# A change to a kernel

A Trainium2 kernel in Tile for eight cores. Each change is traced through the code before it is run; then its result is given, and at the end why.

## The inputs

From the reference program:

~~~python
D_MODEL = 1024
BATCH = 1
SEQ = 512
DEPTH = 1
SSM_EXPAND = 2
SSM_D_INNER = SSM_EXPAND * D_MODEL
SSM_HEAD_DIM = 64
SSM_N_HEADS = SSM_D_INNER // SSM_HEAD_DIM
SSM_N_GROUPS = 8
SSM_D_STATE = 128
SSM_CHUNK = 128
SSM_CONV_DIM = SSM_D_INNER + 2 * SSM_N_GROUPS * SSM_D_STATE
GDN_HEAD_K = 128
GDN_HEAD_V = 128
GDN_N_QK_HEADS = D_MODEL // GDN_HEAD_K
GDN_N_V_HEADS = 2 * GDN_N_QK_HEADS
GDN_KEY_DIM = GDN_N_QK_HEADS * GDN_HEAD_K
GDN_VAL_DIM = GDN_N_V_HEADS * GDN_HEAD_V
GDN_CHUNK = 64
GDN_CONV_DIM = 2 * GDN_KEY_DIM + GDN_VAL_DIM
CONV_K = 4
MLP_HIDDEN = 4 * D_MODEL
EPS = 1e-6
IN_SPLIT_SIZES = (SSM_D_INNER, SSM_CONV_DIM, SSM_N_HEADS, GDN_CONV_DIM, GDN_VAL_DIM,
                  GDN_N_V_HEADS, GDN_N_V_HEADS, D_MODEL, D_MODEL)
IN_PROJ_DIM = sum(IN_SPLIT_SIZES)
kernel_name = "hybrid_ssd_gdn_sandwich_adaln_block"
_first_inputs = setup_float32
_narrow_inputs = setup_float32
~~~

The reference program's inputs, by name, type and shape, before any split over the cores:

~~~text
x: bfloat16 [1, 512, 1024]
c: bfloat16 [1, 1024]
w_ada: bfloat16 [1, 1024, 6144]
b_ada: bfloat16 [1, 6144]
norm_mix_pre: bfloat16 [1, 1024]
norm_mix_post: bfloat16 [1, 1024]
w_in: bfloat16 [1, 1024, 14400]
ssm_conv_w: bfloat16 [1, 4, 4096]
ssm_conv_b: bfloat16 [1, 4096]
ssm_dt_bias: bfloat16 [1, 32]
ssm_A_log: bfloat16 [1, 32]
ssm_D: bfloat16 [1, 32]
ssm_norm_w: bfloat16 [1, 2048]
gdn_conv_w: bfloat16 [1, 4, 4096]
gdn_dt_bias: bfloat16 [1, 16]
gdn_A_log: bfloat16 [1, 16]
gdn_norm_w: bfloat16 [1, 128]
w_ssm_up: bfloat16 [1, 2048, 1024]
w_gdn_up: bfloat16 [1, 2048, 1024]
w_out: bfloat16 [1, 1024, 1024]
norm_mlp_pre: bfloat16 [1, 1024]
norm_mlp_post: bfloat16 [1, 1024]
w_mlp_up: bfloat16 [1, 1024, 4096]
w_mlp_down: bfloat16 [1, 4096, 1024]
~~~

## The kernel

This version passes the check below. Parts that the changes do not touch are left out, as marked.

~~~python
import numpy as np
import ml_dtypes
import concourse.bass as bass
from concourse import mybir
BF = mybir.dt.bfloat16
F32 = mybir.dt.float32
U8 = mybir.dt.uint8
ACT = mybir.ActivationFunctionType
ALU = mybir.AluOpType
GROUPS = [list(range(8))]
EPS = 1e-6
S8 = ("core_a", "core_b", "hbm")
O_Z, O_X, O_B, O_C, O_DT = 0, 2048, 4096, 5120, 6144
O_Q, O_K, O_V, O_ZG, O_BG, O_AG, O_GS, O_GG = 6176, 7200, 8224, 10272, 12320, 12336, 12352, 13376
def input_shard_spec():
    return {
        "ssm_dt_bias": (None, S8), "ssm_A_log": (None, S8), "ssm_D": (None, S8),
        "gdn_dt_bias": (None, S8), "gdn_A_log": (None, S8), "ssm_norm_w": (None, S8),
        "w_mlp_up": (None, None, S8), "w_mlp_down": (None, S8, None),
    }
def _consts():
    i = np.arange(128)
    k, s = i[:, None], i[None, :]
    ident = (k == s)
    upper = (k <= s)
    lower = (k > s)
    ones = np.ones((128, 128))
# ... lines 28 to 34 left out
    cb = np.concatenate([m.astype(np.float32) for m in (ident, upper, lower, ones, nstrict)] + [em.reshape(128, 1024)], 1)
# ... lines 36 to 41 left out
    pair = ((k % 64) == (s % 64)).astype(np.float32)
# ... lines 43 to 47 left out
def kernel(tc, ins, outs):
    nc = tc.nc
    V, A, P, T = nc.vector, nc.scalar, nc.gpsimd, nc.tensor
    PW = nc.gpsimd
# ... lines 52 to 58 left out
    with tc.sbuf_pool(name="ar", bufs=1) as AR, tc.sbuf_pool(name="w", bufs=1) as W, tc.sbuf_pool(name="sm", bufs=2) as SM, \
            tc.psum_pool(name="pa", bufs=4) as PA, tc.psum_pool(name="pb", bufs=4) as PB:
        S0 = 68 * 1024 + 256
        def at(off_kb, shape, dt, name):
            return AR.tile(shape, dt, name=name, offset=int(off_kb * 1024))
        def sat(off_kb, shape, dt, name):
            return AR.tile(shape, dt, name=name, offset=S0 + int(off_kb * 1024))
        def psa(dt=F32, n=512):
            return PA.tile([128, n], dt, name="psa", tag="psa")
        def psb(dt=F32, n=512):
            return PB.tile([128, n], dt, name="psb", tag="psb")
        ctiny = W.tile([128, 8], F32, name="ctiny")
# ... lines 71 to 73 left out
        c_eps, c_one, c_mh = ctiny[:, 0:1], ctiny[:, 1:2], ctiny[:, 2:6]
        xt = [at(12 + 2 * t, [128, 1024], BF, f"xt{t}") for t in range(4)]
        cT = W.tile([128, 8], BF, name="cT")
        wada = at(0, [128, 8, 3, 256], BF, "wada")
        bT = W.tile([128, 3, 2], BF, name="bT")
        mpre = W.tile([128, 8], BF, name="mpre")
        pida = nc.scalar.partition_id()
        def ada_load(j):
            nc.sync.dma_start(out=wada[:, :, j, :],
                              in_=ins["w_ada"][0][:, bass.ds(pid * 256 + j * 2048, 256)].rearrange("(k p) c -> p k c", p=128))
        def bada_load(j):
            nc.scalar.dma_start(out=bT[:, j, :], in_=ins["b_ada"][0, bass.ds(pida * 256 + j * 2048, 256)].rearrange("(h p) -> p h", p=128))
# ... lines 86 to 88 left out
        cb = W.tile([128, cb_np.shape[1]], BF, name="cb")
# ... lines 90 to 94 left out
        cf = W.tile([128, cf_np.shape[1]], F32, name="cf")
        ident, upper, lower, ones, nstrict = [cb[:, i * 128:(i + 1) * 128] for i in range(5)]
        em = cb[:, 640:1664].rearrange("p (i h m) -> p i h m", i=4, h=2)
        identf, pair = cf[:, 0:128], cf[:, 128:256]
        half = cf[:, 256:512].rearrange("p (h m) -> p h m", h=2)
        crow = W.tile([128, 128], BF, name="crow")
        rows = W.tile([128, 128], BF, name="rows")
        V.memset(crow[:], 0.0)
        P.memset(rows[:], 0.0)
        R_SCW, R_GCW, R_SCB = 0, 16, 32
        R_MPOST, R_LPRE, R_LPOST, R_SNW, R_GNW = 0, 8, 16, 24, 26
        scw, gcw = ins["ssm_conv_w"][0], ins["gdn_conv_w"][0]
        def two(src, n):
            return src.rearrange("t (b c) -> t b c", b=2)[:, :, bass.ds(pidg * n, n)]
        for r, n, src in (
# ... lines 110 to 115 left out
            nc.gpsimd.dma_start(out=crow[r:r + n, :], in_=src)
        def conv_row(ti):
            return (R_SCW if ti < 4 else R_GCW) + ((ti % 4) // 2) * 8 + ti % 2
        vec = W.tile([128, 16], BF, name="vec")
# ... lines 120 to 122 left out
        def wload(name, n, off, o):
            t = at(o, [128, 8, n], BF, name)
            nc.sync.dma_start(out=t[:], in_=win[:, bass.ds(pid * n + off, n)].rearrange("(k p) c -> p k c", p=128))
            return t
# ... lines 127 to 132 left out
        mk = W.tile([128, 14, 128], U8, name="mk")
# ... lines 134 to 142 left out
        wgs = wload("wgs", 128, O_GS, 56)
        wgg = wload("wgg", 128, O_GG, 58)
# ... lines 145 to 148 left out
        for r, n, src in (
                (R_GNW, 1, ins["gdn_norm_w"][0:1, :]),
                (R_SNW, 2, ins["ssm_norm_w"][0].rearrange("(a c) -> a c", c=128)),
                (R_MPOST, 8, ins["norm_mix_post"][0].rearrange("(a c) -> a c", c=128)),
                (R_LPRE, 8, ins["norm_mlp_pre"][0].rearrange("(a c) -> a c", c=128)),
                (R_LPOST, 8, ins["norm_mlp_post"][0].rearrange("(a c) -> a c", c=128))):
            nc.sync.dma_start(out=rows[r:r + n, :], in_=src)
        wguB = W.tile([128, 8, 1024], BF, name="wguB")
        wguA = at(0, [128, 8, 1024], BF, "wguA")
        def wgu_load(t, q):
            for hf in range(2):
                nc.sync.dma_start(out=t[:, hf * 4:hf * 4 + 4, :], in_=ins["w_gdn_up"][0, q * 1024 + hf * 512:q * 1024 + hf * 512 + 512, :].rearrange("(k p) c -> p k c", p=128))
        wgu_load(wguB, 1)
        wguk = [wguA[:, k, :] for k in range(8)] + [wguB[:, k, :] for k in range(8)]
        def exchange(dst, src, **kw):
            with tc.collective(replica_groups=GROUPS, shared_outs=[dst], sems=1) as cc:
                (recv,) = cc.sems
                inc = cc.remote_dma_broadcast_einops(dst, src, remote_sem=recv, **kw)
                cc.wait_inc(recv, inc, acquire=[dst])
        with tc.manual_schedule(engines={mybir.EngineType.PE, mybir.EngineType.Activation, mybir.EngineType.DVE}):
            cs = SM.tile([128, 8], F32, name="cs")
# ... lines 170 to 172 left out
            cact = SM.tile([128, 8], BF, name="cact")
            V.tensor_mul(cact[:], cs[:], cT[:])
            def mod_part(j0, n, name):
                ps = psb(F32, 8)
                for j in range(j0, j0 + n):
                    for hf in range(2):
                        c_ = (j - j0) * 2 + hf
                        for k in range(8):
                            T.matmul(ps[:, c_:c_ + 1], wada[:, k, j, hf * 128:hf * 128 + 128], cact[:, k:k + 1], start=k == 0, stop=k == 7)
                loc = W.tile([128, 2 * n], F32, name=name + "l")
                V.tensor_add(loc[:], ps[:, 0:2 * n], bT[:, j0:j0 + n, :].rearrange("p j h -> p (j h)"))
                full = W.tile([128, 8, 2 * n], F32, name=name)
                exchange(full[:], loc[:], repeat="R p f -> S p R f")
                return full
            modA = mod_part(0, 1, "modA")
            hT = at(60, [128, 8, 512], BF, "hT")
            tps = [(psa if k < 3 else psb)(BF, 1024) for k in range(4)]
            for t in range(4):
                junk = sat(0, [128, 1024], BF, f"junk{t}")
                ss = SM.tile([128, 1], F32, name="ss")
                if t % 2 == 0:
                    A.activation(junk[:], xt[t][:], ACT.Square, accum_out=ss[:])
                else:
                    V.scalar_tensor_tensor(junk[:], xt[t][:], 1.0, xt[t][:], ALU.mult, ALU.mult, accum_out=ss[:])
                rs = SM.tile([128, 1], F32, name="rs")
                V.tensor_scalar(ss[:], ss[:], 1.0 / 1024, EPS, ALU.mult, ALU.add)
                PW.tensor_tensor(rs[:], ss[:], c_mh[:, 0:1], ALU.pow)
                xn = sat(2 + 2 * (t % 2), [128, 1024], BF, f"xn{t}")
                V.tensor_scalar_mul(xn[:], xt[t][:], rs[:])
                for k in range(8):
                    T.transpose(tps[k // 2][:, (k % 2) * 512 + t * 128:(k % 2) * 512 + t * 128 + 128], xn[:, k * 128:(k + 1) * 128], ident)
            def bc(ap, n):
                return ap.unsqueeze(1).broadcast_to([128, n, ap.shape[-1]])
            cr_ps = psb(BF, 128)
            T.transpose(cr_ps[:], crow[:], ident)
            cprm = W.tile([128, 128], BF, name="cprm")
            V.tensor_copy(cprm[:], cr_ps[:])
            cpb = W.tile([128, 4], F32, name="cpb")
            V.tensor_copy(cpb[:], cr_ps[:, R_SCB:R_SCB + 4])
            dg = at(36.25, [128, 8, 4, 128], BF, "dg")
            def mk_dg(ti):
                r = conv_row(ti)
                cw = cprm[:, r:r + 8].rearrange("p (j b) -> p j b", b=2)[:, :, 0:1].broadcast_to([128, 4, 128])
                V.tensor_tensor(dg[:, ti], bc(ident, 4), cw, ALU.mult)
            mk_dg(5)
            mk_dg(4)
            eA = SM.tile([128, 6], F32, name="eA")
            A.activation(eA[:], vec[:, 6:12], ACT.Exp)
            sh1 = W.tile([128, 8], F32, name="sh1")
            S1 = W.tile([128, 8], F32, name="S1")
            V.scalar_tensor_tensor(S1[:], modA[:, 4:8, :].rearrange("p r h -> p (r h)"), 1.0, mpre[:], ALU.add, ALU.mult)
            V.tensor_copy(sh1[:], modA[:, 0:4, :].rearrange("p r h -> p (r h)"))
            for k in range(8):
                src = tps[k // 2][:, (k % 2) * 512:(k % 2) * 512 + 512]
                if k % 2 == 0:
                    A.activation(hT[:, k, :], src, ACT.Identity, bias=sh1[:, k:k + 1], scale=S1[:, k:k + 1])
                else:
                    V.tensor_scalar(hT[:, k, :], src, S1[:, k:k + 1], sh1[:, k:k + 1], ALU.mult, ALU.add)
            def proj(wt, off):
                ps = psa()
                for k in range(8):
                    T.matmul(ps[:], wt[:, k, off:off + 128], hT[:, k, :], start=k == 0, stop=k == 7)
                return ps
            coff = {"kT": 18, "qT": 19, "vT0": 20, "vT1": 21, "kn": 22, "qn": 23, "BT": 28, "CT": 29, "xT0": 30, "xT1": 31}
            def conv_in(ps, ti):
                ci = SM.tile([128, 516], BF, name="ci", bufs=3)
                V.memset(ci[:, 0:4], 0.0)
                if ti in (5, 4, 6, 7, 2, 0):
                    V.tensor_copy(ci[:, 4:516], ps[:])
                else:
                    A.copy(ci[:, 4:516], ps[:])
                return ci
            def conv_mm(ci, ti, name):
                p2 = psa()
                for j in range(4):
                    T.matmul(p2[:], dg[:, ti, j, :], ci[:, j + 1:j + 513], start=j == 0, stop=j == 3)
                return p2
            def conv_out(p2, ti, name):
                o = sat(coff[name], [128, 512], BF, name)
                if ti < 4:
                    A.activation(o[:], p2[:], ACT.Silu, bias=cpb[:, ti:ti + 1])
                else:
                    A.activation(o[:], p2[:], ACT.Silu)
                return o
            def conv(wt, off, ti, name):
                return conv_out(conv_mm(conv_in(proj(wt, off), ti), ti, name), ti, name)
            pk = proj(wk, 0)
# ... lines 260 to 265 left out
            raw = SM.tile([128, 4, 6], F32, name="raw")
            V.tensor_tensor(raw[:], sv[:, :, 0:6], bc(vec[:, 0:6], 4), ALU.add)
            ax = SM.tile([128, 4, 6], F32, name="ax")
# ... lines 269 to 271 left out
            sp = W.tile([128, 4, 6], F32, name="sp")
            V.scalar_tensor_tensor(sp[:], raw[:], 0.0, ax[:], ALU.max, ALU.add)
            av = W.tile([128, 4, 6], F32, name="av")
            V.scalar_tensor_tensor(av[:], sp[:], -1.0, bc(eA[:], 4), ALU.mult, ALU.mult)
            beta = W.tile([128, 4, 2], F32, name="beta")
# ... lines 277 to 279 left out
            avb = W.tile([128, 24], BF, name="avb")
# ... lines 281 to 285 left out
            wsE = W.tile([128, 48], F32, name="wsE")
            A.activation(wsE[:], wps[:, 0:48], ACT.Exp)
            wsG, wsS = wsE[:, 0:8].rearrange("p (c h) -> p c h", h=2), wsE[:, 8:24].rearrange("p (c h) -> p c h", h=4)
            ecG = wsE[:, 24:32].rearrange("p (c h) -> p c h", h=2)
            ck = conv_in(pk, 5)
            pv0 = proj(wv, 0)
            p2k = conv_mm(ck, 5, "kT")
            DTg = sat(40, [128, 4, 2, 128], BF, "DTg")
            EBg = sat(42, [128, 4, 2, 128], BF, "EBg")
            DTs = sat(44, [128, 4, 4, 128], BF, "DTs")
            EBs = sat(48, [128, 4, 4, 128], BF, "EBs")
            DN = sat(0, [128, 4, 2, 128], BF, "DN")
            def masked(name, mask, lo, n):
                t = SM.tile([128, 8, 128], BF, name=name)
                V.tensor_tensor(t[:, 0:n, :], bc(mask, n), avb[:, lo:lo + n].unsqueeze(2).broadcast_to([128, n, 128]), ALU.mult)
                return t
            def decay(dst, st, src, q):
                d = psb()
                T.matmul(d[:], st, src[:, q * 4:q * 4 + 4, :].rearrange("p a l -> p (a l)"), start=True, stop=True)
                A.activation(dst, d[:], ACT.Exp)
            fl = lambda t, c, n: t[:, c:c + n].rearrange("p c h l -> p (c h l)")
            aU, aL = masked("aU", upper, 0, 8), masked("aL", lower, 0, 8)
            for q in range(2):
                decay(fl(DN, 2 * q, 2), upper, aL, q)
                decay(fl(DTg, 2 * q, 2), lower, aU, q)
                decay(fl(EBg, 2 * q, 2), ones, aU, q)
            cq = conv_in(pq, 4)
            kT = conv_out(p2k, 5, "kT")
            pv1 = proj(wv, 128)
            mk_dg(6)
            mk_dg(7)
            p2q = conv_mm(cq, 4, "qT")
            qT = conv_out(p2q, 4, "qT")
            cv0 = conv_in(pv0, 6)
            p2v = conv_mm(cv0, 6, "vT0")
            vT = [conv_out(p2v, 6, "vT0")]
            cv1 = conv_in(pv1, 7)
            p2v = conv_mm(cv1, 7, "vT1")
            vT.append(conv_out(p2v, 7, "vT1"))
            for ti in (2, 3, 0, 1):
                mk_dg(ti)
        for j in (1, 2):
            bada_load(j)
        modB = mod_part(1, 2, "modB")
        wgu_load(wguA, 0)
        def tok_sumsq(src, name):
            sq = SM.tile([128, 512], BF, name="sq")
            V.tensor_mul(sq[:], src[:], src[:])
            ps = psb(F32, 4)
            for c in range(4):
                T.matmul(ps[:, c:c + 1], sq[:, c * 128:(c + 1) * 128], ones[:, 0:1], start=True, stop=True)
            o = W.tile([128, 4], F32, name=name)
            V.tensor_scalar_add(o[:], ps[:], EPS)
            return o
        ksq = tok_sumsq(kT, "ksq")
        qsq = tok_sumsq(qT, "qsq")
        V.tensor_scalar_mul(qsq[:], qsq[:], EPS * 128)
        rk2 = W.tile([128, 4], F32, name="rk2")
        V.reciprocal(rk2[:], ksq[:])
        rk1 = W.tile([128, 4], F32, name="rk1")
        PW.tensor_tensor(rk1[:], ksq[:], c_mh, ALU.pow)
        def e2(ap):
            return ap.unsqueeze(2).broadcast_to([128, 4, 2])
        bk2 = W.tile([128, 4, 2], F32, name="bk2")
        V.tensor_tensor(bk2[:], beta[:], e2(rk2[:]), ALU.mult)
        be2 = W.tile([128, 4, 2], F32, name="be2")
        V.tensor_tensor(be2[:], bk2[:], ecG, ALU.mult)
        bv = W.tile([128, 4, 2], F32, name="bv")
        V.tensor_tensor(bv[:], beta[:], e2(rk1[:]), ALU.mult)
        NA = sat(2, [128, 4, 2, 128], BF, "NA")
        AT = sat(4, [128, 4, 2, 128], BF, "AT")
        QE = sat(6, [128, 4, 2, 128], BF, "QE")
        VB = sat(8, [128, 4, 2, 128], BF, "VB")
        KBE = sat(10, [128, 4, 2, 128], BF, "KBE")
        KD = sat(12, [128, 4, 2, 128], BF, "KD")
        def b2(ap, n=2):
            return ap.unsqueeze(1).broadcast_to([128, n, 128])
        for c in range(4):
            sl = slice(c * 128, (c + 1) * 128)
            kk = psb(F32, 256)
            T.matmul(kk[:, 0:128], kT[:, sl], kT[:, sl], start=True, stop=True)
            T.matmul(kk[:, 128:256], kT[:, sl], qT[:, sl], start=True, stop=True)
            kkm = SM.tile([128, 128], BF, name="kkm")
            V.tensor_mul(kkm[:], kk[:, 0:128], nstrict)
            qkm = SM.tile([128, 128], BF, name="qkm")
            V.tensor_mul(qkm[:], kk[:, 128:256], upper)
            for h in range(2):
                V.scalar_tensor_tensor(NA[:, c, h, :], DN[:, c, h, :], bk2[:, c, h:h + 1], kkm[:], ALU.mult, ALU.mult)
            V.tensor_tensor(AT[:, c], DTg[:, c], b2(qkm[:]), ALU.mult)
            P.tensor_tensor(QE[:, c], EBg[:, c], b2(qT[:, sl]), ALU.mult)
            tp = psb(BF, 384)
            T.transpose(tp[:, 0:128], kT[:, sl], ident)
            T.transpose(tp[:, 128:256], vT[0][:, sl], ident)
            T.transpose(tp[:, 256:384], vT[1][:, sl], ident)
            for h in range(2):
                A.activation(KBE[:, c, h, :], tp[:, 0:128], ACT.Copy, scale=be2[:, c, h:h + 1])
                A.activation(KD[:, c, h, :], tp[:, 0:128], ACT.Copy, scale=wsG[:, c, h:h + 1])
                A.activation(VB[:, c, h, :], tp[:, 128 + h * 128:256 + h * 128], ACT.Copy, scale=bv[:, c, h:h + 1])
        TT = sat(14, [128, 4, 2, 128], BF, "TT")
        RR = sat(16, [128, 4, 2, 128], BF, "RR")
        for g in range(2):
            V.tensor_copy(TT[:, 2 * g:2 * g + 2].rearrange("p c h l -> p (c h) l"), b2(ident, 4))
            V.tensor_copy(RR[:, 2 * g:2 * g + 2].rearrange("p c h l -> p (c h) l"), b2(ident, 4))
        prob = lambda t, g: t[:, 2 * g:2 * g + 2].rearrange("p c h l -> p (c h) l")
        for l in range(7):
            for g in range(2):
                n_, t_, r_ = prob(NA, g), prob(TT, g), prob(RR, g)
                p1 = psb()
                p1v = p1[:].rearrange("p (a l) -> p a l", a=4)
                if l == 0:
                    V.copy_predicated(t_, b2(mk[:, 0, :], 4), n_)
                    for q in range(4):
                        T.matmul(p1v[:, q, :], n_[:, q, :], ident, start=True, stop=True)
# ... lines 399 to 402 left out
                pp = SM.tile([128, 4, 128], BF, name="pp")
# ... lines 404 to 406 left out
                for q in range(4):
                    T.matmul(p2v[:, q, :], t_[:, q, :], pp[:, q, :], start=True, stop=True)
                if l < 6:
                    p3 = psb()
                    p3v = p3[:].rearrange("p (a l) -> p a l", a=4)
                    for q in range(4):
                        T.matmul(p3v[:, q, :], pp[:, q, :], t_[:, q, :], start=True, stop=True)
                V.copy_predicated(r_, b2(mk[:, 2 * l + 1, :], 4), p2v)
                if l < 6:
                    V.copy_predicated(t_, b2(mk[:, 2 * l, :], 4), p3v)
        ST = [[W.tile([128, 128], BF, name=f"ST{h}_{i}") for i in range(2)] for h in range(2)]
        oT = [sat(24 + h, [128, 512], BF, f"oT{h}") for h in range(2)]
        for c in range(4):
            for h in range(2):
                if c > 0:
                    wp = psb(F32, 128)
                    T.matmul(wp[:], KBE[:, c, h, :], RR[:, c, h, :], start=True, stop=True)
                    wT = SM.tile([128, 128], BF, name="wT")
                    A.mul(wT[:], wp[:], -1.0)
                vp = psb(F32, 128)
                T.matmul(vp[:], RR[:, c, h, :], VB[:, c, h, :], start=True, stop=c == 0)
                if c > 0:
                    T.matmul(vp[:], wT[:], ST[h][c % 2][:], start=False, stop=True)
                vn = SM.tile([128, 128], BF, name="vn")
# ... lines 431 to 444 left out
        pr_ps = psb(BF, 128)
        T.transpose(pr_ps[:], rows[:], ident)
        prm = W.tile([128, 128], F32, name="prm")
        V.tensor_copy(prm[:], pr_ps[:])
        zg = []
        for i in range(2):
            ps = proj(wzg, 128 * i)
            o = sat(26 + i, [128, 512], BF, f"zg{i}")
            A.activation(o[:], ps[:], ACT.Silu)
            zg.append(o)
        ygs = W.tile([128, 8, 2, 64], BF, name="ygs")
        v8 = lambda ap: ap.rearrange("p (s t) -> p s t", s=8)
        def bcast_rstd(sq_list, scale, extra):
            ps = psb(F32, 4)
            for c in range(4):
                for i, sq in enumerate(sq_list):
                    T.matmul(ps[:, c:c + 1], sq[:, c * 128:(c + 1) * 128], ones[:, 0:1], start=i == 0, stop=i == len(sq_list) - 1)
            t = SM.tile([128, 4], F32, name="nt")
            if extra is None:
                V.tensor_scalar(t[:], ps[:], scale, EPS, ALU.mult, ALU.add)
            else:
                V.scalar_tensor_tensor(t[:], ps[:], scale, extra, ALU.mult, ALU.add)
            PW.tensor_tensor(t[:], t[:], c_mh, ALU.pow)
            rb = psb()
            for c in range(4):
                dd = SM.tile([128, 128], BF, name="dd")
                V.tensor_scalar_mul(dd[:], ident, t[:, c:c + 1])
                T.matmul(rb[:, c * 128:(c + 1) * 128], ones, dd[:], start=True, stop=True)
            return rb
        for h in range(2):
            zw = SM.tile([128, 512], BF, name="zw")
            V.tensor_scalar_mul(zw[:], zg[h][:], prm[:, R_GNW:R_GNW + 1])
            sq = SM.tile([128, 512], BF, name="sq")
            V.tensor_mul(sq[:], oT[h][:], oT[h][:])
            V.tensor_mul(zw[:], zw[:], oT[h][:])
            rb = bcast_rstd([sq[:]], 1.0 / 128, qsq[:])
            V.tensor_tensor(ygs[:, :, h, :], v8(zw[:]), v8(rb[:]), ALU.mult)
        ygd = W.tile([128, 8, 2, 64], BF, name="ygd")
        exchange(ygd[:].rearrange("p r a t -> p r (a t)"), ygs[:].rearrange("p r a t -> p r (a t)"), rearrange="R p S f -> S p R f")
        for c in range(0, 4, 2):
            aU = masked("aU", upper, 8 + 4 * c, 8)
            for q in range(2):
                decay(fl(DTs, c + q, 1), lower, aU, q)
                decay(fl(EBs, c + q, 1), ones, aU, q)
        BT = conv(wB, 0, 2, "BT")
        CT = conv(wC, 0, 3, "CT")
        xT = [conv(wx, 128 * i, i, f"xT{i}") for i in range(2)]
        Dc = W.tile([128, 2], F32, name="Dc")
        for i in range(2):
            for hh in range(2):
                V.tensor_copy(Dc[hh * 64:hh * 64 + 64, i:i + 1], vec[hh * 64:hh * 64 + 64, 12 + 2 * i + hh:13 + 2 * i + hh])
        yT = [sat(34 + i, [128, 512], BF, f"yT{i}") for i in range(2)]
        Sst = [W.tile([128, 4, 64], BF, name=f"Sst{i}") for i in range(2)]
        for c in range(4):
            sl = slice(c * 128, (c + 1) * 128)
            cps = psb(F32, 128)
            T.matmul(cps[:], BT[:, sl], CT[:, sl], start=True, stop=True)
            cbm = SM.tile([128, 128], BF, name="cbm")
            V.tensor_mul(cbm[:], cps[:], upper)
            MM = SM.tile([128, 4, 128], BF, name="MM")
            V.tensor_tensor(MM[:], DTs[:, c], b2(cbm[:], 4), ALU.mult)
            tp = psb(BF, 384)
            T.transpose(tp[:, 0:128], xT[0][:, sl], ident)
            T.transpose(tp[:, 128:256], xT[1][:, sl], ident)
            T.transpose(tp[:, 256:384], BT[:, sl], ident)
            xd = SM.tile([128, 4, 64], BF, name="xd")
            V.tensor_tensor(xd[:], tp[:, 0:256].rearrange("p (h q) -> p h q", h=4),
                            sp[:, c, 2:6].unsqueeze(2).broadcast_to([128, 4, 64]), ALU.mult)
            if c < 3:
                xw = SM.tile([128, 4, 64], BF, name="xw")
                V.tensor_tensor(xw[:], xd[:], wsS[:, c, :].unsqueeze(2).broadcast_to([128, 4, 64]), ALU.mult)
                Bs = SM.tile([128, 128], BF, name="Bs")
                A.copy(Bs[:], tp[:, 256:384])
            if c > 0:
                CE = SM.tile([128, 4, 128], BF, name="CE")
                P.tensor_tensor(CE[:], EBs[:, c], b2(CT[:, sl], 4), ALU.mult)
            for i in range(2):
                yp = psb(F32, 128)
                for hh in range(2):
                    h = 2 * i + hh
                    o = yp[hh * 64:hh * 64 + 64, :]
                    T.matmul(o, xd[:, h, :], MM[:, h, :], start=True, stop=c == 0)
                    if c > 0:
                        T.matmul(o, Sst[c % 2][:, h, :], CE[:, h, :], start=False, stop=True)
                V.scalar_tensor_tensor(yT[i][:, sl], xT[i][:, sl], Dc[:, i:i + 1], yp[:], ALU.mult, ALU.add)
            if c < 3:
                sps_ = psb(F32, 256)
                T.matmul(sps_[:], Bs[:], xw[:].rearrange("p h q -> p (h q)"), start=True, stop=True)
                nxt = Sst[(c + 1) % 2]
                pv = sps_[:].rearrange("p (h q) -> p h q", h=4)
                if c == 0:
                    A.copy(nxt[:], pv)
                else:
                    V.tensor_tensor(nxt[:], Sst[c % 2][:], EBs[:, c, :, 127:128].broadcast_to([128, 4, 64]), ALU.mult)
                    V.tensor_tensor(nxt[:], nxt[:], pv, ALU.add)
        zs = []
        for i in range(2):
            ps = proj(wz, 128 * i)
            o = sat(32 + i, [128, 512], BF, f"zs{i}")
            A.activation(o[:], ps[:], ACT.Silu)
            zs.append(o)
        gsrc = W.tile([128, 8, 2, 64], BF, name="gsrc")
        for i, w_ in enumerate((wgs, wgg)):
            ps = proj(w_, 0)
            th = SM.tile([128, 512], BF, name="sq")
            A.activation(th[:], ps[:], ACT.Tanh, scale=0.5)
            V.tensor_scalar(gsrc[:, :, i, :], th[:].rearrange("p (s t) -> p s t", s=8), 0.5, 0.5, ALU.mult, ALU.add)
        gdst = W.tile([128, 8, 2, 64], BF, name="gdst")
        exchange(gdst[:].rearrange("p r a t -> p r (a t)"), gsrc[:].rearrange("p r a t -> p r (a t)"), rearrange="R p S f -> S p R f")
        yss = W.tile([128, 8, 2, 64], BF, name="yss")
        yz = []
        sqs = []
# ... lines 557 to 566 left out
        ysd = W.tile([128, 8, 2, 64], BF, name="ysd")
        exchange(ysd[:].rearrange("p r a t -> p r (a t)"), yss[:].rearrange("p r a t -> p r (a t)"), rearrange="R p S f -> S p R f")
        wsuq = [at(16 + 8 * q, [128, 4, 1024], BF, f"wsu{q}") for q in range(4)]
        def wsu_load(q):
            nc.sync.dma_start(out=wsuq[q][:], in_=ins["w_ssm_up"][0, q * 512:(q + 1) * 512, :].rearrange("(k p) c -> p k c", p=128))
# ... lines 572 to 577 left out
        for hf in range(2):
            nc.sync.dma_start(out=wo[:, hf * 4:hf * 4 + 4, :], in_=ins["w_out"][0, hf * 512:hf * 512 + 512, :].rearrange("(k p) c -> p k c", p=128))
        v42 = lambda ap: ap.rearrange("p (r h) -> p r h", h=2)
        G1 = W.tile([128, 8], F32, name="G1")
        V.tensor_tensor(v42(G1[:]), modB[:, 0:4, 0:2], v42(prm[:, R_MPOST:R_MPOST + 8]), ALU.mult)
        sh2 = W.tile([128, 8], F32, name="sh2")
        V.tensor_copy(v42(sh2[:]), modB[:, 4:8, 0:2])
        S2 = W.tile([128, 8], F32, name="S2")
        V.scalar_tensor_tensor(v42(S2[:]), modB[:, 0:4, 2:4], 1.0, v42(prm[:, R_LPRE:R_LPRE + 8]), ALU.add, ALU.mult)
        G2 = W.tile([128, 8], F32, name="G2")
        V.tensor_tensor(v42(G2[:]), modB[:, 4:8, 2:4], v42(prm[:, R_LPOST:R_LPOST + 8]), ALU.mult)
        xoT = W.tile([128, 8, 64], F32, name="xoT")
        xp = psb(BF, 512)
        for k in range(8):
            T.transpose(xp[:, k * 64:(k + 1) * 64], xo[:, k * 128:(k + 1) * 128], ident[0:64, 0:64])
        A.copy(xoT[:].rearrange("p k t -> p (k t)"), xp[:])
        g2p = psb()
        for k in range(4):
            for hh in range(2):
                dgk = SM.tile([128, 128], F32, name="dgk")
                V.tensor_scalar_mul(dgk[:], identf, G2[:, hh * 4 + k:hh * 4 + k + 1])
                T.matmul(g2p[:, k * 128:(k + 1) * 128], half[:, hh, :], dgk[:], start=hh == 0, stop=hh == 1)
        g2r = W.tile([128, 512], F32, name="g2r")
        A.copy(g2r[:], g2p[:])
        wup = sat(0, [128, 8, 512], BF, "wup")
        nc.sync.dma_start(out=wup[:], in_=ins["w_mlp_up"][0].rearrange("(k p) c -> p k c", p=128))
        wdn = sat(8, [128, 4, 1024], BF, "wdn")
        nc.sync.dma_start(out=wdn[:], in_=ins["w_mlp_down"][0].rearrange("(k p) c -> p k c", p=128))
        def upproj(wt, src):
            ps = psa()
            for d in range(8):
                for k in range(16):
                    T.matmul(ps[:, d * 64:(d + 1) * 64], wt[k][:, d * 128:(d + 1) * 128], src[:, k // 2, k % 2, :], start=k == 0, stop=k == 15)
            return ps
        gup = upproj(wguk, ygd)
        mg = at(64, [128, 8, 64], F32, "mg")
# ... lines 614 to 617 left out
        mT = W.tile([128, 8, 64], BF, name="mT")
# ... lines 619 to 625 left out
        bt8 = lambda ap: ap.unsqueeze(1).broadcast_to([128, 8, 64])
        def rms64(dst, sqv):
            ps = psb(F32, 64)
            for k in range(8):
                T.matmul(ps[:], ones, sqv[:, k, :], start=k == 0, stop=k == 7)
            A.activation(dst, ps[:], ACT.Sqrt, bias=c_eps, scale=1.0 / 1024)
            V.reciprocal(dst, dst)
        sq1 = SM.tile([128, 8, 64], BF, name="sq1")
        A.activation(sq1[:], opv, ACT.Square)
        og = SM.tile([128, 8, 64], F32, name="og", bufs=1)
        V.tensor_tensor(og[:], opv, b64(G1[:]), ALU.mult)
        r1 = SM.tile([128, 64], F32, name="r1")
        rms64(r1[:], sq1)
        x1 = W.tile([128, 8, 64], F32, name="x1")
        V.tensor_tensor(og[:], og[:], bt8(r1[:]), ALU.mult)
        V.tensor_add(x1[:], og[:], xoT[:])
        sq2 = SM.tile([128, 8, 64], BF, name="sq1")
        A.activation(sq2[:], x1[:], ACT.Square)
        xs2 = SM.tile([128, 8, 64], F32, name="og", bufs=1)
        V.tensor_tensor(xs2[:], x1[:], b64(S2[:]), ALU.mult)
        r2 = SM.tile([128, 64], F32, name="r1")
        rms64(r2[:], sq2)
        V.tensor_tensor(xs2[:], xs2[:], bt8(r2[:]), ALU.mult)
        h2 = W.tile([128, 8, 64], BF, name="h2")
        V.tensor_tensor(h2[:], xs2[:], b64(sh2[:]), ALU.add)
        h2a = sat(16, [128, 8, 8, 64], BF, "h2a")
        exchange(h2a[:].rearrange("p r k t -> p r (k t)"), h2[:].rearrange("p k t -> p (k t)"), repeat="R p f -> S p R f")
        x1p = psb()
        for k in range(4):
            for hh in range(2):
                T.matmul(x1p[hh * 64:hh * 64 + 64, k * 128:(k + 1) * 128], x1[:, hh * 4 + k, :], identf, start=True, stop=True)
        x1r = W.tile([128, 512], F32, name="x1r")
        A.copy(x1r[:], x1p[:])
        hid = [sat(48 + m, [128, 512], BF, f"hid{m}") for m in range(4)]
        for m in range(4):
            ps = psa()
            for k in range(8):
                T.matmul(ps[:], wup[:, k, m * 128:(m + 1) * 128], h2a[:, :, k, :], start=k == 0, stop=k == 7)
            rl = SM.tile([128, 512], BF, name="sq")
# ... lines 665 to 683 left out
        junk2 = SM.tile([128, 512], BF, name="sq")
        fs = SM.tile([128, 1], F32, name="fs")
        A.activation(junk2[:], fp[:], ACT.Square, accum_out=fs[:])
        fg = SM.tile([128, 8, 64], F32, name="og", bufs=1)[:].rearrange("p a b -> p (a b)")
# ... lines 688 to 690 left out
        fr = SM.tile([128, 1], F32, name="fr")
        A.activation(fr[:], f2[:], ACT.Sqrt, bias=c_eps, scale=1.0 / 1024)
        V.reciprocal(fr[:], fr[:])
        fo = W.tile([128, 512], BF, name="fo")
# ... lines 695 to 701 left out
~~~

## The check

Each version is built for the chip and then run in the instruction-level simulator with its race detector on. The run must end, and the outputs must be finite and agree with the reference within bounds. A version can fail by a data race, a semaphore race, a deadlock, NaN or inf, wrong values, a read of memory that it has not written, or a refusal by the build. The simulator fills memory that was never written with NaN and refuses most reads of bytes that still belong to an earlier tile. Tile gives a tile its slot at its first write; tiles of one tag take their slots in the order in which the code first writes them, while other ready work may be reordered; a deadlock over slots is found when the kernel is built.

## Change 1, to the kernel above

~~~diff
--- before.py
+++ after.py
@@ -185,22 +185,24 @@
                 exchange(full[:], loc[:], repeat="R p f -> S p R f")
                 return full
             modA = mod_part(0, 1, "modA")
+            hps = psb()
+            def heat(n):
+                for _ in range(n):
+                    T.matmul(hps[:], ident, cb[:, 0:512], start=True, stop=True)
+            heat(2)
             hT = at(60, [128, 8, 512], BF, "hT")
             tps = [(psa if k < 3 else psb)(BF, 1024) for k in range(4)]
             for t in range(4):
                 junk = sat(0, [128, 1024], BF, f"junk{t}")
                 ss = SM.tile([128, 1], F32, name="ss")
-                if t % 2 == 0:
-                    A.activation(junk[:], xt[t][:], ACT.Square, accum_out=ss[:])
-                else:
-                    V.scalar_tensor_tensor(junk[:], xt[t][:], 1.0, xt[t][:], ALU.mult, ALU.mult, accum_out=ss[:])
+                A.activation(junk[:], xt[t][:], ACT.Square, scale=1.0 / 32, accum_out=ss[:])
                 rs = SM.tile([128, 1], F32, name="rs")
-                V.tensor_scalar(ss[:], ss[:], 1.0 / 1024, EPS, ALU.mult, ALU.add)
-                PW.tensor_tensor(rs[:], ss[:], c_mh[:, 0:1], ALU.pow)
+                P.tensor_scalar(rs[:], ss[:], EPS, -0.5, ALU.add, ALU.pow)
                 xn = sat(2 + 2 * (t % 2), [128, 1024], BF, f"xn{t}")
                 V.tensor_scalar_mul(xn[:], xt[t][:], rs[:])
                 for k in range(8):
                     T.transpose(tps[k // 2][:, (k % 2) * 512 + t * 128:(k % 2) * 512 + t * 128 + 128], xn[:, k * 128:(k + 1) * 128], ident)
+                heat(1)
             def bc(ap, n):
                 return ap.unsqueeze(1).broadcast_to([128, n, ap.shape[-1]])
             cr_ps = psb(BF, 128)
@@ -216,6 +218,7 @@
                 V.tensor_tensor(dg[:, ti], bc(ident, 4), cw, ALU.mult)
             mk_dg(5)
             mk_dg(4)
+            heat(3)
             eA = SM.tile([128, 6], F32, name="eA")
             A.activation(eA[:], vec[:, 6:12], ACT.Exp)
             sh1 = W.tile([128, 8], F32, name="sh1")
@@ -224,7 +227,7 @@
             V.tensor_copy(sh1[:], modA[:, 0:4, :].rearrange("p r h -> p (r h)"))
             for k in range(8):
                 src = tps[k // 2][:, (k % 2) * 512:(k % 2) * 512 + 512]
-                if k % 2 == 0:
+                if k % 4 < 2:
                     A.activation(hT[:, k, :], src, ACT.Identity, bias=sh1[:, k:k + 1], scale=S1[:, k:k + 1])
                 else:
                     V.tensor_scalar(hT[:, k, :], src, S1[:, k:k + 1], sh1[:, k:k + 1], ALU.mult, ALU.add)
@@ -295,63 +298,80 @@
             DTs = sat(44, [128, 4, 4, 128], BF, "DTs")
             EBs = sat(48, [128, 4, 4, 128], BF, "EBs")
             DN = sat(0, [128, 4, 2, 128], BF, "DN")
-            def masked(name, mask, lo, n):
-                t = SM.tile([128, 8, 128], BF, name=name)
-                V.tensor_tensor(t[:, 0:n, :], bc(mask, n), avb[:, lo:lo + n].unsqueeze(2).broadcast_to([128, n, 128]), ALU.mult)
+            def masked(eng, t, mask, lo):
+                eng.tensor_tensor(t[:], bc(mask, 8), avb[:, lo:lo + 8].unsqueeze(2).broadcast_to([128, 8, 128]), ALU.mult)
                 return t
-            def decay(dst, st, src, q):
-                d = psb()
+            def decay(dst, st, src, q, pool=psb):
+                d = pool()
                 T.matmul(d[:], st, src[:, q * 4:q * 4 + 4, :].rearrange("p a l -> p (a l)"), start=True, stop=True)
                 A.activation(dst, d[:], ACT.Exp)
             fl = lambda t, c, n: t[:, c:c + n].rearrange("p c h l -> p (c h l)")
-            aU, aL = masked("aU", upper, 0, 8), masked("aL", lower, 0, 8)
+            aU = masked(V, SM.tile([128, 8, 128], BF, name="aU", bufs=1), upper, 0)
+            aL = SM.tile([128, 8, 128], BF, name="aL", bufs=1)
+            for i in range(8):
+                A.activation(aL[:, i, :], lower, ACT.Copy, scale=av[:, i // 2, i % 2:i % 2 + 1])
+            aUs = [masked(P, sat(28 + 2 * i, [128, 8, 128], BF, f"aUs{i}"), upper, 8 + 8 * i) for i in range(2)]
             for q in range(2):
+                decay(fl(DTg, 2 * q, 2), lower, aU, q)
                 decay(fl(DN, 2 * q, 2), upper, aL, q)
-                decay(fl(DTg, 2 * q, 2), lower, aU, q)
+            for q in range(2):
                 decay(fl(EBg, 2 * q, 2), ones, aU, q)
             cq = conv_in(pq, 4)
             kT = conv_out(p2k, 5, "kT")
             pv1 = proj(wv, 128)
+            cv0 = conv_in(pv0, 6)
+            p2q = conv_mm(cq, 4, "qT")
             mk_dg(6)
+            qT = conv_out(p2q, 4, "qT")
             mk_dg(7)
-            p2q = conv_mm(cq, 4, "qT")
-            qT = conv_out(p2q, 4, "qT")
-            cv0 = conv_in(pv0, 6)
             p2v = conv_mm(cv0, 6, "vT0")
+            def tok_sumsq(src, name):
+                sq = SM.tile([128, 512], BF, name="sq")
+                V.tensor_mul(sq[:], src[:], src[:])
+                ps = psb(F32, 4)
+                for c in range(4):
+                    T.matmul(ps[:, c:c + 1], sq[:, c * 128:(c + 1) * 128], ones[:, 0:1], start=True, stop=True)
+                o = W.tile([128, 4], F32, name=name)
+                V.tensor_scalar_add(o[:], ps[:], EPS)
+                return o
+            ksq = tok_sumsq(kT, "ksq")
+            rk2 = W.tile([128, 4], F32, name="rk2")
+            V.reciprocal(rk2[:], ksq[:])
+            rk1 = W.tile([128, 4], F32, name="rk1")
+            P.tensor_tensor(rk1[:], ksq[:], c_mh, ALU.pow)
+            def e2(ap):
+                return ap.unsqueeze(2).broadcast_to([128, 4, 2])
+            bk2 = W.tile([128, 4, 2], F32, name="bk2")
+            V.tensor_tensor(bk2[:], beta[:], e2(rk2[:]), ALU.mult)
+            be2 = W.tile([128, 4, 2], F32, name="be2")
+            V.tensor_tensor(be2[:], bk2[:], ecG, ALU.mult)
+            bv = W.tile([128, 4, 2], F32, name="bv")
+            V.tensor_tensor(bv[:], beta[:], e2(rk1[:]), ALU.mult)
             vT = [conv_out(p2v, 6, "vT0")]
             cv1 = conv_in(pv1, 7)
             p2v = conv_mm(cv1, 7, "vT1")
             vT.append(conv_out(p2v, 7, "vT1"))
-            for ti in (2, 3, 0, 1):
-                mk_dg(ti)
+            qsq = tok_sumsq(qT, "qsq")
+            V.tensor_scalar_mul(qsq[:], qsq[:], EPS * 128)
+            TT = sat(14, [128, 4, 2, 128], BF, "TT")
+            RR = sat(16, [128, 4, 2, 128], BF, "RR")
+            for g in range(2):
+                V.tensor_copy(TT[:, 2 * g:2 * g + 2].rearrange("p c h l -> p (c h) l"), bc(ident, 4))
+                V.tensor_copy(RR[:, 2 * g:2 * g + 2].rearrange("p c h l -> p (c h) l"), bc(ident, 4))
+            for c in range(4):
+                for aU_, q in ((aUs[c // 2], c % 2),):
+                    decay(fl(DTs, c, 1), lower, aU_, q, psa)
+                    decay(fl(EBs, c, 1), ones, aU_, q, psa)
+            Dc = W.tile([128, 2], F32, name="Dc")
+            for i in range(2):
+                for hh in range(2):
+                    V.tensor_copy(Dc[hh * 64:hh * 64 + 64, i:i + 1], vec[hh * 64:hh * 64 + 64, 12 + 2 * i + hh:13 + 2 * i + hh])
         for j in (1, 2):
             bada_load(j)
         modB = mod_part(1, 2, "modB")
         wgu_load(wguA, 0)
-        def tok_sumsq(src, name):
-            sq = SM.tile([128, 512], BF, name="sq")
-            V.tensor_mul(sq[:], src[:], src[:])
-            ps = psb(F32, 4)
-            for c in range(4):
-                T.matmul(ps[:, c:c + 1], sq[:, c * 128:(c + 1) * 128], ones[:, 0:1], start=True, stop=True)
-            o = W.tile([128, 4], F32, name=name)
-            V.tensor_scalar_add(o[:], ps[:], EPS)
-            return o
-        ksq = tok_sumsq(kT, "ksq")
-        qsq = tok_sumsq(qT, "qsq")
-        V.tensor_scalar_mul(qsq[:], qsq[:], EPS * 128)
-        rk2 = W.tile([128, 4], F32, name="rk2")
-        V.reciprocal(rk2[:], ksq[:])
-        rk1 = W.tile([128, 4], F32, name="rk1")
-        PW.tensor_tensor(rk1[:], ksq[:], c_mh, ALU.pow)
-        def e2(ap):
-            return ap.unsqueeze(2).broadcast_to([128, 4, 2])
-        bk2 = W.tile([128, 4, 2], F32, name="bk2")
-        V.tensor_tensor(bk2[:], beta[:], e2(rk2[:]), ALU.mult)
-        be2 = W.tile([128, 4, 2], F32, name="be2")
-        V.tensor_tensor(be2[:], bk2[:], ecG, ALU.mult)
-        bv = W.tile([128, 4, 2], F32, name="bv")
-        V.tensor_tensor(bv[:], beta[:], e2(rk1[:]), ALU.mult)
+        wup = W.tile([128, 8, 512], BF, name="wup")
+        nc.sync.dma_start(out=wup[:], in_=ins["w_mlp_up"][0].rearrange("(k p) c -> p k c", p=128))
         NA = sat(2, [128, 4, 2, 128], BF, "NA")
         AT = sat(4, [128, 4, 2, 128], BF, "AT")
         QE = sat(6, [128, 4, 2, 128], BF, "QE")
@@ -372,7 +392,6 @@
             for h in range(2):
                 V.scalar_tensor_tensor(NA[:, c, h, :], DN[:, c, h, :], bk2[:, c, h:h + 1], kkm[:], ALU.mult, ALU.mult)
             V.tensor_tensor(AT[:, c], DTg[:, c], b2(qkm[:]), ALU.mult)
-            P.tensor_tensor(QE[:, c], EBg[:, c], b2(qT[:, sl]), ALU.mult)
             tp = psb(BF, 384)
             T.transpose(tp[:, 0:128], kT[:, sl], ident)
             T.transpose(tp[:, 128:256], vT[0][:, sl], ident)
@@ -381,11 +400,6 @@
                 A.activation(KBE[:, c, h, :], tp[:, 0:128], ACT.Copy, scale=be2[:, c, h:h + 1])
                 A.activation(KD[:, c, h, :], tp[:, 0:128], ACT.Copy, scale=wsG[:, c, h:h + 1])
                 A.activation(VB[:, c, h, :], tp[:, 128 + h * 128:256 + h * 128], ACT.Copy, scale=bv[:, c, h:h + 1])
-        TT = sat(14, [128, 4, 2, 128], BF, "TT")
-        RR = sat(16, [128, 4, 2, 128], BF, "RR")
-        for g in range(2):
-            V.tensor_copy(TT[:, 2 * g:2 * g + 2].rearrange("p c h l -> p (c h) l"), b2(ident, 4))
-            V.tensor_copy(RR[:, 2 * g:2 * g + 2].rearrange("p c h l -> p (c h) l"), b2(ident, 4))
         prob = lambda t, g: t[:, 2 * g:2 * g + 2].rearrange("p c h l -> p (c h) l")
         for l in range(7):
             for g in range(2):
@@ -414,6 +428,8 @@
                 V.copy_predicated(r_, b2(mk[:, 2 * l + 1, :], 4), p2v)
                 if l < 6:
                     V.copy_predicated(t_, b2(mk[:, 2 * l, :], 4), p3v)
+        for c in range(1, 4):
+            P.tensor_tensor(QE[:, c], EBg[:, c], b2(qT[:, c * 128:(c + 1) * 128]), ALU.mult)
         ST = [[W.tile([128, 128], BF, name=f"ST{h}_{i}") for i in range(2)] for h in range(2)]
         oT = [sat(24 + h, [128, 512], BF, f"oT{h}") for h in range(2)]
         for c in range(4):
@@ -452,7 +468,13 @@
             o = sat(26 + i, [128, 512], BF, f"zg{i}")
             A.activation(o[:], ps[:], ACT.Silu)
             zg.append(o)
-        ygs = W.tile([128, 8, 2, 64], BF, name="ygs")
+        gy = W.tile([128, 8, 4, 64], BF, name="gy")
+        for i, w_ in enumerate((wgs, wgg)):
+            ps = proj(w_, 0)
+            th = SM.tile([128, 512], BF, name="sq")
+            A.activation(th[:], ps[:], ACT.Tanh, scale=0.5)
+            V.tensor_scalar(gy[:, :, 2 + i, :], th[:].rearrange("p (s t) -> p s t", s=8), 0.5, 0.5, ALU.mult, ALU.add)
+        ygs = gy[:, :, 0:2, :]
         v8 = lambda ap: ap.rearrange("p (s t) -> p s t", s=8)
         def bcast_rstd(sq_list, scale, extra):
             ps = psb(F32, 4)
@@ -464,7 +486,7 @@
                 V.tensor_scalar(t[:], ps[:], scale, EPS, ALU.mult, ALU.add)
             else:
                 V.scalar_tensor_tensor(t[:], ps[:], scale, extra, ALU.mult, ALU.add)
-            PW.tensor_tensor(t[:], t[:], c_mh, ALU.pow)
+            P.tensor_tensor(t[:], t[:], c_mh, ALU.pow)
             rb = psb()
             for c in range(4):
                 dd = SM.tile([128, 128], BF, name="dd")
@@ -479,31 +501,25 @@
             V.tensor_mul(zw[:], zw[:], oT[h][:])
             rb = bcast_rstd([sq[:]], 1.0 / 128, qsq[:])
             V.tensor_tensor(ygs[:, :, h, :], v8(zw[:]), v8(rb[:]), ALU.mult)
-        ygd = W.tile([128, 8, 2, 64], BF, name="ygd")
-        exchange(ygd[:].rearrange("p r a t -> p r (a t)"), ygs[:].rearrange("p r a t -> p r (a t)"), rearrange="R p S f -> S p R f")
-        for c in range(0, 4, 2):
-            aU = masked("aU", upper, 8 + 4 * c, 8)
-            for q in range(2):
-                decay(fl(DTs, c + q, 1), lower, aU, q)
-                decay(fl(EBs, c + q, 1), ones, aU, q)
+        gyd = W.tile([128, 8, 4, 64], BF, name="gyd")
+        exchange(gyd[:].rearrange("p r a t -> p r (a t)"), gy[:].rearrange("p r a t -> p r (a t)"), rearrange="R p S f -> S p R f")
+        ygd, gdst = gyd[:, :, 0:2, :], gyd[:, :, 2:4, :]
+        for ti in (2, 3, 0, 1):
+            mk_dg(ti)
         BT = conv(wB, 0, 2, "BT")
         CT = conv(wC, 0, 3, "CT")
         xT = [conv(wx, 128 * i, i, f"xT{i}") for i in range(2)]
-        Dc = W.tile([128, 2], F32, name="Dc")
-        for i in range(2):
-            for hh in range(2):
-                V.tensor_copy(Dc[hh * 64:hh * 64 + 64, i:i + 1], vec[hh * 64:hh * 64 + 64, 12 + 2 * i + hh:13 + 2 * i + hh])
         yT = [sat(34 + i, [128, 512], BF, f"yT{i}") for i in range(2)]
         Sst = [W.tile([128, 4, 64], BF, name=f"Sst{i}") for i in range(2)]
         for c in range(4):
             sl = slice(c * 128, (c + 1) * 128)
-            cps = psb(F32, 128)
+            cps = psa(F32, 128)
             T.matmul(cps[:], BT[:, sl], CT[:, sl], start=True, stop=True)
             cbm = SM.tile([128, 128], BF, name="cbm")
             V.tensor_mul(cbm[:], cps[:], upper)
             MM = SM.tile([128, 4, 128], BF, name="MM")
             V.tensor_tensor(MM[:], DTs[:, c], b2(cbm[:], 4), ALU.mult)
-            tp = psb(BF, 384)
+            tp = psa(BF, 384)
             T.transpose(tp[:, 0:128], xT[0][:, sl], ident)
             T.transpose(tp[:, 128:256], xT[1][:, sl], ident)
             T.transpose(tp[:, 256:384], BT[:, sl], ident)
@@ -519,7 +535,7 @@
                 CE = SM.tile([128, 4, 128], BF, name="CE")
                 P.tensor_tensor(CE[:], EBs[:, c], b2(CT[:, sl], 4), ALU.mult)
             for i in range(2):
-                yp = psb(F32, 128)
+                yp = psa(F32, 128)
                 for hh in range(2):
                     h = 2 * i + hh
                     o = yp[hh * 64:hh * 64 + 64, :]
@@ -528,7 +544,7 @@
                         T.matmul(o, Sst[c % 2][:, h, :], CE[:, h, :], start=False, stop=True)
                 V.scalar_tensor_tensor(yT[i][:, sl], xT[i][:, sl], Dc[:, i:i + 1], yp[:], ALU.mult, ALU.add)
             if c < 3:
-                sps_ = psb(F32, 256)
+                sps_ = psa(F32, 256)
                 T.matmul(sps_[:], Bs[:], xw[:].rearrange("p h q -> p (h q)"), start=True, stop=True)
                 nxt = Sst[(c + 1) % 2]
                 pv = sps_[:].rearrange("p (h q) -> p h q", h=4)
@@ -543,14 +559,6 @@
             o = sat(32 + i, [128, 512], BF, f"zs{i}")
             A.activation(o[:], ps[:], ACT.Silu)
             zs.append(o)
-        gsrc = W.tile([128, 8, 2, 64], BF, name="gsrc")
-        for i, w_ in enumerate((wgs, wgg)):
-            ps = proj(w_, 0)
-            th = SM.tile([128, 512], BF, name="sq")
-            A.activation(th[:], ps[:], ACT.Tanh, scale=0.5)
-            V.tensor_scalar(gsrc[:, :, i, :], th[:].rearrange("p (s t) -> p s t", s=8), 0.5, 0.5, ALU.mult, ALU.add)
-        gdst = W.tile([128, 8, 2, 64], BF, name="gdst")
-        exchange(gdst[:].rearrange("p r a t -> p r (a t)"), gsrc[:].rearrange("p r a t -> p r (a t)"), rearrange="R p S f -> S p R f")
         yss = W.tile([128, 8, 2, 64], BF, name="yss")
         yz = []
         sqs = []
@@ -586,12 +594,15 @@
         V.scalar_tensor_tensor(v42(S2[:]), modB[:, 0:4, 2:4], 1.0, v42(prm[:, R_LPRE:R_LPRE + 8]), ALU.add, ALU.mult)
         G2 = W.tile([128, 8], F32, name="G2")
         V.tensor_tensor(v42(G2[:]), modB[:, 4:8, 2:4], v42(prm[:, R_LPOST:R_LPOST + 8]), ALU.mult)
+        with tc.manual_schedule(engines={mybir.EngineType.Activation}):
+            A.copy(ctiny[:, 6:7], yss[:, 0, 0, 0:1])
+            A.preload_act_table_set("sqrt_and_others")
         xoT = W.tile([128, 8, 64], F32, name="xoT")
-        xp = psb(BF, 512)
+        xp = psa(BF, 512)
         for k in range(8):
             T.transpose(xp[:, k * 64:(k + 1) * 64], xo[:, k * 128:(k + 1) * 128], ident[0:64, 0:64])
         A.copy(xoT[:].rearrange("p k t -> p (k t)"), xp[:])
-        g2p = psb()
+        g2p = psa()
         for k in range(4):
             for hh in range(2):
                 dgk = SM.tile([128, 128], F32, name="dgk")
@@ -599,8 +610,6 @@
                 T.matmul(g2p[:, k * 128:(k + 1) * 128], half[:, hh, :], dgk[:], start=hh == 0, stop=hh == 1)
         g2r = W.tile([128, 512], F32, name="g2r")
         A.copy(g2r[:], g2p[:])
-        wup = sat(0, [128, 8, 512], BF, "wup")
-        nc.sync.dma_start(out=wup[:], in_=ins["w_mlp_up"][0].rearrange("(k p) c -> p k c", p=128))
         wdn = sat(8, [128, 4, 1024], BF, "wdn")
         nc.sync.dma_start(out=wdn[:], in_=ins["w_mlp_down"][0].rearrange("(k p) c -> p k c", p=128))
         def upproj(wt, src):
@@ -650,6 +659,9 @@
         V.tensor_tensor(h2[:], xs2[:], b64(sh2[:]), ALU.add)
         h2a = sat(16, [128, 8, 8, 64], BF, "h2a")
         exchange(h2a[:].rearrange("p r k t -> p r (k t)"), h2[:].rearrange("p k t -> p (k t)"), repeat="R p f -> S p R f")
+        hps = psb()
+        for _ in range(10):
+            T.matmul(hps[:], h2[:, 0:2, :].rearrange("p k t -> p (k t)"), wdn[:, 0, 0:512], start=True, stop=True)
         x1p = psb()
         for k in range(4):
             for hh in range(2):
~~~

### Trace

1. Hunks in order.
   - `hps`/`heat`: PE matmuls into one psb slot. Statistics: all Square on ACT, then a P add/pow.
   - hT: work split by `k % 4 < 2`.
   - `masked` takes an engine and tile. aL is built on ACT, `aUs` at sat 28 and 30, and `decay` gets a pool argument.
   - Manual block reordered: ksq, rk, qsq, TT, RR, the DTs/EBs decays and Dc move in; `mk_dg` for 2, 3, 0, 1 moves out.
   - `wup` moves to W. QE moves after the level loop, for c = 1..3 only.
   - `gy`/`gyd` merge two exchanges. SSM PSUM tiles, xp and g2p go to psa.
   - Table preload with a write of ctiny column 6. Ten late matmuls into a second `hps`.

2. Does `hps` exhaust psb (4 slots)? First writes in PE order: mod `ps` slot 0, `hps` slot 1, `tps[3]` slot 2 (t=0, k=6), `cr_ps` slot 3. The next psb tile can take slot 0, freed by `V.tensor_add(loc...)`. `hps` ends at `heat(3)`, which needs only `ident` and `cb`. `tps[3]` ends with hT k=7. psa holds `tps[0..2]`, and `pk` has the fourth slot. No tile waits on a later one. Each heat matmul uses `start=True, stop=True`, 512 fp32 columns, exactly one 2 KiB bank, so nothing accumulates. cb is at least 1664 wide, so `cb[:, 0:512]` is inside.

3. Statistics: Square of x/32 summed over 1024 gives sum x²/1024, the same mean as before. `P.tensor_scalar(rs, ss, EPS, -0.5, add, pow)` gives (mean+eps)^-0.5. Both operands are SBUF fp32, and P touches no PSUM. The old kernel already used pow on P. junk tiles share sat 0 and are all written by ACT; ss has two slots, and t=2 waits for P's read at t=0, which depends only on ACT t=0. This closes.

4. hT split: k=0,1 (bank tps0) ACT, k=2,3 (tps1) DVE, k=4,5 ACT, k=6,7 DVE. Each bank now has one reader engine, which suits the Trainium skill's PSUM page: two engines on one bank and quadrant collide.

5. aL indices: i runs 0..7 with `av[:, i // 2, i % 2]`: i=0 is chunk 0 head 0, i=3 chunk 1 head 1, i=7 chunk 3 head 1. `fl(DN, 2*q, 2)` flattens (c h l) in the same order. `sp[:, c, 2:6]` is the SSM part, so 0:2 is the GDN part. The scale is a [128,1] fp32 pointer. av is written by DVE before this, and ACT reaches aL after wsE, with no cycle back. The avb fill lies in left-out lines, but aU's 0:8 use of it is unchanged.

6. aUs: old starts were 8+4c for c=0,2, i.e. 8 and 16; new starts are 8+8i, also 8 and 16. For c=3, `aUs[1]`, q=1 gives entries 4..7, the same as c=2, q=1 before. aUs0 occupies sat 28..30, aUs1 30..32. BT, CT, xT0, xT1 use those bytes later; their first writes follow the last decay reads, and the tile release orders them. DTs ends at 48, EBs at 52; neither overlaps.

7. Could the manual order of PE, ACT and DVE lock on psa?
   - Known users: pk, pq, pv0, p2k fill four slots.
   - pv1 takes pk's (freed by ck), p2q pq's (cq), p2v6 pv0's (cv0, now earlier on DVE), p2v7 p2k's (kT).
   - The psa decays that follow find pv1's slot, freed by cv1, and p2q's, freed by qT. Then vT0 and vT1 free the others, ahead of the exps on ACT.
   - DVE runs ksq, rk2, bk2, be2, bv, then cv1. bv waits for `rk1` on P, which needs only ksq and c_mh. ksq needs kT, earlier on ACT, and its PE matmuls come right after p2v6, which needs dg6, earlier on DVE.
   - p2v7 waits for cv1, and cv1 does not wait for it. qsq's matmuls wait for qT through its multiply on DVE, which stands behind cv1.
   - ci has three buffers: ck, cq, cv0, then cv1 over ck, whose reader p2k is earlier on PE.

   No cycle appears.

8. psb in that block: six decays, each freed by its exp in the same order on PE and ACT (DTg, DN for q=0, 1, then two EBg). The sumsq tiles follow. DTg waits for aU on DVE, DN for aL on ACT ahead of any exp. This also closes.

9. Names: `bc(ident, 4)` replaces `b2(ident, 4)`, giving the same [128,4,128]; bc, e2 and tok_sumsq are defined before use. TT and RR at sat 14..18 precede kT at 18 without overlap. dg tiles 0..3 are written by `mk_dg` just before the convs; cprm is a persistent W tile.

10. Is QE[:, 0] read without being written? Lines 431 to 444 are left out. The printed neighbours use wT, KBE and `ST[h][c % 2]` only under `c > 0`, and ST has no initial write before c=0. A QE·ST product at c=0 would read an unwritten ST, so a passing kernel cannot make that product there. Another use of QE[:, 0] cannot be excluded from the print. QE c=1..3 reads EBg (sat 42..44) and qT (sat 19), which no printed tile overwrites before then.

11. gy: [128,8,4,64]; rows 0:2 written by the two h trips, 2:4 by the gates, all before the exchange reads it. The folded row is 256 elements on both sides. `ygd[:, k//2, k%2, :]` reaches rows 0 and 1; gdst is rows 2 and 3. Uses of gdst are left out, but the shape [128,8,2,64] is kept. The merged exchange keeps its own semaphore and acquire. wgs and wgg sit at 56..60, untouched then by wguA (0..16).

12. psa in the SSM loop: cps, tp, yp, yp, sps for c=0 takes slots 0,1,2,3,0. sps needs cps freed by cbm; the next cps needs tp freed by xd and Bs; neither waits on sps. At c=3 there is no sps. xp and g2p follow the zs projections, whose readers are earlier. No lock.

13. Space: wup adds 8 KiB; aU and aL drop from two to one buffer, saving 4 KiB; gy and gyd replace four 2 KiB tiles. Net +4 KiB, and the full sum is not formable from the print. AR ends near 68.25+52 = 120.25 KiB and the large printed W tile is 16 KiB; the other W and SM tiles come on top, so this does not show how near the 208 KiB limit is.

14. ctiny column 6: c_eps, c_one, c_mh cover 0..5, so no constant is overwritten. The source is a [128,1] slice of yss, written before its exchange. The preload only changes which table set is active; the ScalarE page says a missing function gives silent garbage, but the compiler back end places a load before activations needing one. How the builder treats the explicit call is not visible.

15. Late `hps`: the h2 slice is 128x128 bf16, the moving wdn 512 columns. h2 is written, wdn's DMA was issued earlier and tracked, and nothing reads the result. One psb slot beside x1p is affordable. `heat` is not called after the name is rebound.

16. No failing step was met. The riskiest new access is the moved chain on DVE and P before cv1, closed by `P.tensor_tensor(rk1[:], ksq[:], c_mh, ALU.pow)` needing nothing later; the remaining doubts are QE[:, 0] and the preload call. The forecast is a pass.

Verdict before the run: it passes the check (chance of passing: 77 in 100).

### Result

The version was refused by the build.

~~~text
AssertionError: tensor_scalar on nc.gpsimd: op0=add and op1=pow must each be one of bypass, add, subtract, mult, max, min, is_equal, is_gt, is_ge, is_le, is_lt, the Pool engine's TENSOR_SCALAR op set (neuron-cc: NCC_IXCG966 "Instruction engine check failed (Pool)"; a bit-vector op pair is a Vector-engine-only form there, NCC_IBIR766). not_equal and the bit-vector ops run on nc.vector.tensor_scalar; divide, pow, mod and abs_max on neither engine's tensor_scalar
~~~

## Trying a fix

The build refuses a `tensor_scalar` on `nc.gpsimd` with `op0=add` and `op1=pow`. The one such call is `P.tensor_scalar(rs[:], ss[:], EPS, -0.5, ALU.add, ALU.pow)`, which change 1 puts into the statistics loop. `add` is in the printed Pool set, `pow` is not, and the message says that neither engine's `tensor_scalar` takes `pow`, so moving the call to `V` cures nothing. The old kernel raised to the power through `PW.tensor_tensor` with `c_mh`, a different instruction that passed; the other printed `pow` calls have that form. A repair must form (ss + EPS)^-0.5 without `pow` in a `tensor_scalar`. Two Pool `tensor_tensor` calls do so and keep the arithmetic off the Vector engine, as the change intended: an add of `c_eps`, then `pow` with `c_mh[:, 0:1]`.

~~~diff
--- before.py
+++ after.py
@@ -198,5 +198,6 @@
                 A.activation(junk[:], xt[t][:], ACT.Square, scale=1.0 / 32, accum_out=ss[:])
                 rs = SM.tile([128, 1], F32, name="rs")
-                P.tensor_scalar(rs[:], ss[:], EPS, -0.5, ALU.add, ALU.pow)
+                P.tensor_tensor(ss[:], ss[:], c_eps, ALU.add)
+                P.tensor_tensor(rs[:], ss[:], c_mh[:, 0:1], ALU.pow)
                 xn = sat(2 + 2 * (t % 2), [128, 1024], BF, f"xn{t}")
                 V.tensor_scalar_mul(xn[:], xt[t][:], rs[:])
~~~

Both new calls are `tensor_tensor` on [128, 1] fp32 tiles in SBUF; `pow` in this form already passed on Pool. `c_eps` is likely 1e-6, as its use as the bias of both `Sqrt` calls suggests, and Square with scale 1/32 already supplies the mean. No tile, slot or byte is added, and Tile orders the two Pool calls. What may still surface is a fault that the early refusal hid: `preload_act_table_set`, the SBUF total, or `QE[:, 0]` in left-out lines. Chance of passing: 77 in 100.

The patched version passed the check.

The run confirms that the patched build is accepted and its outputs stay within bounds; it was not run on a chip. The patch cures the fault and gives up only the fusion of add and power into one instruction. That `c_eps` holds EPS is a guess at left-out lines, resting on its use in the `Sqrt` calls; a passing run need not show so small a term. No other `tensor_scalar` on Pool is printed.

## Why change 1 failed

The rule that decides is the builder's: each operation of a Pool `tensor_scalar` must be in the set for that instruction on that engine, whatever Pool accepts in other forms. Before the change, `V.tensor_scalar` took `mult` and `add`, and the power went through `PW.tensor_tensor`, with its exponent as a tensor operand. That split kept these lines legal.

On a chip. The build refuses this version, so no program exists and nothing reaches a chip.

The trace in hindsight. Step 3 went wrong. It reached the very line and closed it with "Both operands are SBUF fp32, and P touches no PSUM. The old kernel already used pow on P." The first sentence checks memory and dtype only. The second carries legality from one instruction to another.

The printed code showed the warning: beside `PW.tensor_tensor(..., ALU.pow)`, the new `P.tensor_scalar(..., ALU.add, ALU.pow)` is a form with no printed precedent. The exact operation list is stated by the message; the printed code shows only that the form was untried.

Step 16 repeated the miss by naming the rk1 chain as riskiest, although rk1 keeps the accepted `tensor_tensor` form. Its doubts about `QE[:, 0]` and the preload call are not faults that the check met: the patched version leaves both as the change had them.

To carry over. When an edit writes a `tensor_scalar`, whether by fusing two instructions or by moving one to another engine, check each operation against the set allowed for that instruction on that engine; an operation accepted in `tensor_tensor` on Pool is no evidence for `tensor_scalar` there.
